# A change to a kernel

A Trainium2 kernel in raw Bass. Each change is traced through the code before it is run; then its result is given, and at the end why.

## The inputs

From the reference program:

~~~python
D_MODEL = 1024
BATCH = 1
SEQ = 256
DEPTH = 2
N_MIXERS = 2
N_HGRN_LAYERS = (DEPTH + 1) // 2
N_DSA_LAYERS = DEPTH // 2
HGRN_EXPAND = 128
HGRN_HEADS = D_MODEL // HGRN_EXPAND
HGRN_DK = HGRN_EXPAND
HGRN_DV = D_MODEL // HGRN_HEADS
HGRN_CHUNK = 32
ATT_HEADS = 16
ATT_HEAD_DIM = D_MODEL // ATT_HEADS
ATT_KV_HEADS = 2
ATT_GROUP = ATT_HEADS // ATT_KV_HEADS
IDX_HEADS = 8
IDX_HEAD_DIM = 64
TOPK_MAX = 256
Q_BLOCK = 128
DSA_SPLITS = (ATT_HEADS * ATT_HEAD_DIM, ATT_KV_HEADS * ATT_HEAD_DIM, ATT_KV_HEADS * ATT_HEAD_DIM,
              IDX_HEADS * IDX_HEAD_DIM, IDX_HEAD_DIM, IDX_HEADS)
DSA_IN_WIDTH = sum(DSA_SPLITS)
REL_BUCKETS = 32
REL_MAX_DIST = 128
D_FF = 2816
CONV_WIDTH = 3
EPS = 1e-6
NEG_BIG = -1e30
TINY = 1e-30
N_EVEN = (DEPTH + 1) // 2
N_ODD = DEPTH // 2
N_NORMS = 6
D_FF_2 = ((8 * D_MODEL // 3 + 127) // 128) * 128
FFN_RES = 0.5
SB_HEADS = 8
SB_HEAD_DIM = 64
SB_WIDTH = SB_HEADS * SB_HEAD_DIM
SB_BLOCK = 128
CONV_CH = D_MODEL // 2
def setup_inputs(seed=0):
    out = dict(first_inputs(seed))
    for name, value in second_inputs(seed + 1).items():
        if name != "x":
            out[name + "_2"] = value
    return out
def setup_inputs(seed=0):
    import zlib
    import numpy as np
    out = dict(_drawn_inputs(seed))
    spreads = {}
    factors = {'gla_b_gate_2': 8.0}
    for name, (base, spread) in spreads.items():
        noise = np.random.default_rng([zlib.crc32(name.encode()), seed]).standard_normal(out[name].shape)
        drawn = base * np.exp(spread * noise) if base else spread * noise
        out[name] = __import__('jax').numpy.asarray(drawn.astype(out[name].dtype))
    for name, factor in factors.items():
        out[name] = (out[name] * factor).astype(out[name].dtype)
    return out
~~~

## The kernel

This version passes the check below. Parts that the changes do not touch are left out, as marked.

~~~python
from contextlib import ExitStack
import math
import numpy as np
import concourse.bass as bass
from concourse import mybir
F32 = mybir.dt.float32
F32R = mybir.dt.float32r
BF16 = mybir.dt.bfloat16
U8 = mybir.dt.uint8
ALU = mybir.AluOpType
ACT = mybir.ActivationFunctionType
AX_X = mybir.AxisListType.X
P = 128
D = 1024
SEQ = 256
NTB = SEQ // P
NK = D // P
FF = 2816
SLAB = 256
NF = FF // SLAB
RING = 4
# ... lines 22 to 51 left out
FFN_SLOTS = [(2, 3, 0, 1), (0, 1, 2, 3), (2, 3, 0, 1), (0, 1, 2, 3), (2, 3, 0, 1), (1, 2, 3, 0)]
# ... lines 53 to 76 left out
def group_of(groups, k):
    return next(n for n, g in enumerate(groups) if k in range(NK)[g])
# ... lines 79 to 81 left out
    def __call__(self, sem, more=1):
        self.n[sem] = self.n.get(sem, 0) + more
        return self.n[sem]
class Uses:
# ... lines 86 to 88 left out
    def take(self, slot, dmas=1):
        u = self.uses[slot]
        self.uses[slot] += 1
        self.dmas[slot] += 16 * dmas
        return u, self.dmas[slot]
    def skip(self, slot, n):
        self.uses[slot] += n
        self.dmas[slot] += 16 * n
def build(nc, A, out):
    with ExitStack() as ctx:
        def sb(name, shape, dt=F32):
            return ctx.enter_context(nc.sbuf_tensor(name, shape, dt))
        def sem(name):
            return ctx.enter_context(nc.semaphore(name))
        raw = [sb(f"raw{s}", [P, 2048]) for s in range(RING)]
# ... lines 104 to 111 stand in the diff
        const = sb("const", [P, CONST_COLS])
        level_mask = sb("level_mask", [P, len(LEVELS), P], U8)
        cols = sb("cols", [P, 640])
        small = sb("small", [P, 160])
        arena = sb("arena", [P, 16384])
        ps = ctx.enter_context(nc.psum_tensor("ps", [P, 8, 512], F32))
# ... lines 118 to 135 left out
        ln_std = small[:, 144:146]
        ln_rstd = small[:, 146:148]
        def words(a, n):
            return arena[:, a:a + n]
        proj = words(0, 16 * 512).rearrange("p (s n) -> p s n", n=512)
# ... lines 141 to 146 stand in the diff
        bias_x = words(8192, 16 * 256).rearrange("p (h c) -> p h c", h=ATT_HEADS)
        row_of, row_src, n_rows = {}, [], 0
        for name, src in [
            ("attn_norm", A["attn_norm"].rearrange("l (c p) -> (l c) p", p=P)),
            ("ffn_norm", A["ffn_norm"].rearrange("l (c p) -> (l c) p", p=P)),
# ... lines 152 to 154 left out
            ("ffn_conv_w", A["ffn_conv_w"].rearrange("l k (c p) -> (l k c) p", p=P)),
            ("ffn_conv_b", A["ffn_conv_b"].rearrange("l (c p) -> (l c) p", p=P)),
# ... lines 157 to 162 left out
        ]:
            row_of[name] = n_rows
# ... lines 165 to 177 left out
        def col(name, i=0):
            c = row_of[name] + i
            return cols[:, c:c + 1]
        raw_full = [sem(f"raw_full{s}") for s in range(RING)]
        hi_done = [sem(f"hi_done{s}") for s in range(RING)]
        slab_ready = [sem(f"slab_ready{s}") for s in range(RING)]
        slab_used = [sem(f"slab_used{s}") for s in range(RING)]
# ... lines 185 to 188 left out
        bias_vec_done, bias_out, bias_in = sem("bias_vec_done"), sem("bias_out"), sem("bias_in")
        gain_in, gate_in = sem("gain_in"), sem("gate_in")
        h_half, h_ready, y_gained = sem("h_half"), sem("h_ready"), sem("y_gained")
        rms_sq, rms_eps = sem("rms_sq"), sem("rms_eps")
        eps_set, rms_std = sem("eps_set"), sem("rms_std")
# ... lines 194 to 200 stand in the diff
        conv_done = [sem(f"conv_done{b}") for b in range(2)]
        silu_done = [sem(f"silu_done{b}") for b in range(2)]
        gt_done = [sem(f"gt_done{b}") for b in range(2)]
        gt_hi = [sem(f"gt_hi{b}") for b in range(2)]
        g_ready = sem("g_ready")
# ... lines 206 to 222 left out
        def col_slab(w, c0, n=SLAB):
            return w[:, bass.ds(c0, n)].rearrange("(c p) n -> p c n", p=P)
        def row_slab(w, r0):
            return w[bass.ds(r0, SLAB), :].rearrange("(c p) n -> p c n", p=P)
# ... lines 227 to 233 left out
        FFNS = [ffn_w[0], ffn_w[1], ffn1_w[0], ffn2_w[0], ffn1_w[1], ffn2_w[1]]
# ... lines 235 to 261 left out
        def hyb_views():
            return dict(
                q=words(0, 1024).rearrange("p (c t) -> p c t", t=SEQ), k_all=words(1024, 1024),
                k=words(1024, 1024).rearrange("p (c t) -> p c t", t=SEQ),
                gate=words(3072, 1024).rearrange("p (s c t) -> p s c t", s=2, t=SEQ),
# ... lines 267 to 282 left out
        def _(sp):
            ring = Uses()
            def load(slot, pieces):
                u, _ = ring.take(slot, len(pieces))
                sp.wait_ge(slab_ready[slot], u + 1)
                for dst, src in pieces:
                    sp.dma_start(dst, src).then_inc(raw_full[slot], 16)
            def load_four_columns(w, c0, n):
                with sp.Fori(0, n) as i:
                    for s in range(RING):
                        sp.wait_ge(slab_ready[s], i + (ring.uses[s] + 1))
                        sp.dma_start(raw_cols(s), col_slab(w, i * (RING * SLAB) + (c0 + s * SLAB))).then_inc(raw_full[s], 16)
# ... lines 295 to 303 left out
            def load_ffn_and_bias(f):
                up, down = FFNS[f]
# ... lines 306 to 321 left out
            def load_ffn(f):
                up, down = FFNS[f]
# ... lines 324 to 329 left out
                with sp.Fori(0, NF - 2) as i:
                    sp.wait_ge(slab_ready[c], i + (ring.uses[c] + 1))
                    sp.dma_start(raw_cols(c), col_slab(up, i * SLAB + 2 * SLAB)).then_inc(raw_full[c], 16)
                    sp.wait_ge(slab_ready[d], i + (ring.uses[d] + 1))
                    sp.dma_start(raw_cols(d), col_slab(up, i * SLAB + (FF + 2 * SLAB))).then_inc(raw_full[d], 16)
                    sp.wait_ge(slab_ready[a], i + (ring.uses[a] + 1))
                    sp.dma_start(raw_rows(a), row_slab(down, i * SLAB + SLAB)).then_inc(raw_full[a], 16)
# ... lines 337 to 382 left out
        def _(pool):
            ring = Uses()
            def low(slot, u):
                pool.wait_ge(hi_done[slot], u + 1)
                pool.tensor_tensor(w_lo[slot][:, :], raw[slot][:, :], w_hi[slot][:, :].bitcast(F32), ALU.subtract)\
                    .then_inc(slab_ready[slot], 1)
# ... lines 389 to 424 left out
            for tb in range(NTB):
# ... lines 426 to 430 left out
                for g in range(0, ATT_HEADS, 4):
                    S = (tb + 1) * P
                    dst = bias_x[:, g:g + 4, :] if tb else dsa["bias_0"][:, g:g + 4, :]
                    pool.tensor_tensor(dst, bias_x[:, g:g + 4, SEQ - S:SEQ],
                                       dsa["mask"][:, tb, 0:S].unsqueeze(1).broadcast_to([P, 4, S]), ALU.add).then_inc(at_bias, 1)
# ... lines 436 to 445 left out
        def _(act):
# ... lines 447 to 451 left out
            def high(slot, u, full):
                act.wait_ge(raw_full[slot], full)
                act.wait_ge(slab_used[slot], u + 1)
                act.activation(w_hi[slot][:, :], raw[slot][:, :], ACT.Copy).then_inc(hi_done[slot], 1)
# ... lines 456 to 466 left out
            def evacuate(s, dst, scale=1.0, func=ACT.Copy, bank=None):
                act.wait_ge(slab_used[s], ring.uses[s] + 1)
                ins = act.activation(dst, ps[:, 4 + s if bank is None else bank, :], func, scale=scale).then_inc(proj_free[s], 1)
# ... lines 470 to 490 left out
            def square_first(tb):
                act.wait_ge(x_in[tb], 16)
                for part in range(2):
                    square_half(tb, part, h[:, tb, part * 512:part * 512 + 512], D ** -0.5)
                root_of_sum(tb)
            def square_product(tb, last, half):
                scale = (2.0 if half else 1.0) * D ** -0.5
                act.wait_ge(y_half, want(y_half))
                square_half(tb, 0, ps[:, 2 * tb, :], scale)
                if tb == 0:
                    act.wait_ge(half_done, want(half_done))
                else:
                    act.wait_ge(slab_used[last], ring.uses[last] + 1)
                square_half(tb, 1, ps[:, 2 * tb + 1, :], scale)
                root_of_sum(tb)
            def split_block(tb, groups, gains):
                before = want(turned, NK // 2) - NK // 2
                for g, gain in zip(groups, gains):
                    act.wait_ge(turned, before + (g.stop + 1) // 2)
                    act.activation(block_chunks(x_hi, tb, g), turned_chunks(tb, g), ACT.Copy, scale=gain).then_inc(x_hi_done, 1)
            def split_normed(tb, name, i):
# ... lines 512 to 518 stand in the diff
                act.wait_ge(slab_used[b_], ring.uses[b_] + 1)
                act.activation(ff_tok[:, 1, :], ps[:, 2, :], ACT.Copy).then_inc(tok_copied, 1)
                a0, c0, d0 = ring.uses[a], ring.uses[c_] - 1, ring.uses[d] - 1
                ma, mc, md = ring.dmas[a], ring.dmas[c_] - 16, ring.dmas[d] - 16
                def up_done(b, i):
                    if i is None:
                        act.wait_ge(tok_turned, 2 * f + b + 1)
                    elif b == 0:
                        act.wait_ge(up_half, i + h0)
                    else:
                        act.wait_ge(slab_used[d], i + (d0 + 1))
                def start_gate(b, i, odd):
                    up_done(b, i)
                    i = 0 if i is None else i
                    bank = ps[:, 4 + 2 * odd + b, :]
                    if conv:
                        for g in range(2):
                            c = i * 2 + (row_of["ffn_conv_w"] + f_conv * 132 + 88 + g * 22 + b)
                            cb = i * 2 + (row_of["ffn_conv_b"] + f_conv * 44 + g * 22 + b)
                            ins = act.activation(ff_c[:, b, g, :], bank[:, g * SEQ:g * SEQ + SEQ], ACT.Identity,
                                                 bias=cols[:, bass.ds(cb, 1)], scale=cols[:, bass.ds(c, 1)])
                        ins.then_inc(conv_in[b], 1)
# ... lines 541 to 548 stand in the diff
                        act.wait_ge(slab_used[a], i + (a0 + 1))
                    dst = x_hi if last else g_hi
                    act.activation(dst[:, b, :], ff_g[:, b, :], ACT.Copy).then_inc(gt_hi[b], 1)
                def body(i, odd):
                    high(c_, i + c0, i * 16 + (mc + 16))
                    start_gate(0, i, odd)
                    start_gate(1, i, odd)
                    if conv:
                        conv_silu(0, i)
                    high(d, i + d0, i * 16 + (md + 16))
                    if conv:
                        conv_silu(1, i)
# ... lines 561 to 587 stand in the diff
            act.dma_start(ident, A["shape_const"][:, IDENT:IDENT + P]).then_inc(first_in, 16)
            p0, t, k, src = row_src[0]
            act.dma_start(rows[p0:p0 + k, t, :], src).then_inc(first_in, 16)
            act.wait_ge(eps_set, 1)
            preload(ACT.Sqrt)
            for tb in range(NTB):
                square_first(tb)
            preload(ACT.Sigmoid)
            def columns(a, z, times):
                act.wait_ge(rows_turned, times)
                act.activation(cols[:, a:z], ps[:, 0:2, :].rearrange("p b n -> p (b n)")[:, a:z], ACT.Copy).then_inc(cols_ready, 1)
# ... lines 599 to 605 left out
            def linear_attention(H, values, gates, groups, gains):
# ... lines 607 to 609 left out
                for s, j in gates:
                    evacuate(s, la["gate"][:, j * 512:j * 512 + 512], func=ACT.Silu)
                    high_one(s)
                preload(ACT.Sqrt)
                for tb in range(NTB):
# ... lines 615 to 618 left out
                    act.activation(head_std[:, tb * H:tb * H + H], head_ssq[:, tb * H:tb * H + H], ACT.Sqrt, scale=H / D,
                                   bias=eps_col).then_inc(la_std, 1)
# ... lines 621 to 623 left out
            for s in range(RING):
                high_one(s)
                act.wait_ge(slab_used[s], ring.uses[s])
# ... lines 627 to 643 left out
            def normed_ffn(f, norm, updates, conv=False, f_conv=0, after_out=True, last=None, half=False, gain=None, first=True):
                a, b_, c_, _ = FFN_SLOTS[f]
# ... lines 646 to 691 left out
            act.wait_ge(slab_used[0], ring.uses[0] + 1)
            for j in range(2):
                half = slice(64 * j, 64 * j + 64)
                ins = act.activation(dsa["k"][half, :, j, :], ps[half, 4, :].rearrange("p (g t) -> p g t", t=SEQ), ACT.Copy,
                                     scale=-64 ** -0.5)
# ... lines 697 to 699 left out
            def exps(n):
# ... lines 701 to 703 left out
                act.activation(logit, logit, ACT.Exp, scale=-1.0,
                               bias=dsa["att_min"][:, n:n + 1], accum_out=dsa["att_sum"][:, n:n + 1]).then_inc(at_exp, 1)
# ... lines 706 to 726 left out
            for l in range(2):
# ... lines 728 to 740 left out
                if l == 0:
# ... lines 742 to 797 left out
                    for c in range(4):
                        act.wait_ge(cv_back, c // 2 + 1)
                        act.activation(hyb["cs"][:, c, :], ps[:, 6 + c // 2, c % 2 * SEQ:c % 2 * SEQ + SEQ], ACT.Silu,
                                       bias=col("conv_ln_b_2", c), scale=col("conv_ln_g_2", c)).then_inc(cv_silu, 1)
# ... lines 802 to 843 left out
        def _(dve):
# ... lines 845 to 853 left out
            def copy_product(s, at, parts=(P, 512), scale=1.0, bank=None):
# ... lines 855 to 857 left out
                dst, src = arena[0:parts[0], at:at + parts[1]], ps[0:parts[0], 4 + s if bank is None else bank, 0:parts[1]]
                dve.tensor_scalar(dst, src, scale, None, ALU.mult).then_inc(proj_free[s], 1)
# ... lines 860 to 862 left out
            def copy_four(n, at):
                with dve.Fori(0, n) as i:
                    for s in range(RING):
                        dve.wait_ge(slab_used[s], i + (used[s] + 2))
                        dve.tensor_copy(arena[:, bass.ds(i * 2048 + (at + s * 512), 512)], ps[:, 4 + s, :]).then_inc(proj_free[s], 1)
# ... lines 868 to 870 left out
            def add_eps(tb, eps):
                dve.wait_ge(rms_sq, want(rms_sq, 2) - 1)
                dve.tensor_scalar(ssq_eps[:, tb:tb + 1], ssq[:, 2 * tb:2 * tb + 1], eps, None, ALU.add).then_inc(rms_eps, 1)
# ... lines 874 to 878 left out
            def split_block(tb, groups, gains):
                for g, gain in zip(groups, gains):
                    if g.start % 2 == 0:
                        dve.wait_ge(x_hi_done, want(x_hi_done, 2 // (g.stop - g.start)))
                    dve.scalar_tensor_tensor(block_chunks(x_lo, tb, g), turned_chunks(tb, g), gain,
                                             block_chunks(x_hi, tb, g).bitcast(F32), ALU.mult, ALU.subtract).then_inc(x_ready, 1)
            def split_normed(tb, name, i):
                split_block(tb, EACH, [col(name, i * NK + c) for c in range(NK)])
            def scaled_block(tb):
                add_eps(tb, EPS)
                r = inverse_rms(tb)
                for half in range(2):
                    at = slice(half * 512, half * 512 + 512)
                    dve.tensor_scalar(xn[:, tb, at], h[:, tb, at], r, None, ALU.mult).then_inc(xn_ready, 1)
            def product_done(tb, last):
                if tb == 0:
                    dve.wait_ge(half_done, want(half_done))
                else:
                    dve.wait_ge(slab_used[last], used[last] + 1)
            def add_block(tb, last):
                for half, done in enumerate((h_half, h_ready)):
# ... lines 900 to 904 left out
                    dve.tensor_tensor(h[:, tb, at], h[:, tb, at], flat(2 * tb + half), ALU.add).then_inc(done, 1)
            def gain_block(tb, last, eps):
                want(y_half)
                def gain(half):
                    at = slice(half * 512, half * 512 + 512)
                    dve.tensor_tensor(xn[:, tb, at], flat(2 * tb + half), gain_row[:, at], ALU.mult).then_inc(y_gained, 1)
# ... lines 911 to 915 left out
            def add_normed_block(tb):
                r = inverse_rms(tb)
                dve.wait_ge(y_gained, want(y_gained, 2))
                for half, done in enumerate((h_half, h_ready)):
                    at = slice(half * 512, half * 512 + 512)
                    dve.scalar_tensor_tensor(h[:, tb, at], xn[:, tb, at], r, h[:, tb, at], ALU.mult, ALU.add).then_inc(done, 1)
            def final_block(tb):
                add_eps(tb, EPS)
                r = inverse_rms(tb)
                for half, done in enumerate((h_half, h_ready)):
                    at = slice(half * 512, half * 512 + 512)
                    dve.scalar_tensor_tensor(h[:, tb, at], h[:, tb, at], r, gain_row[:, at], ALU.mult, ALU.mult).then_inc(done, 1)
# ... lines 928 to 930 left out
            def low_one(slot):
                u, _ = lows.take(slot)
                dve.wait_ge(hi_done[slot], u + 1)
                dve.tensor_tensor(w_lo[slot][:, :], raw[slot][:, :], w_hi[slot][:, :].bitcast(F32), ALU.subtract)\
                    .then_inc(slab_ready[slot], 1)
            def low_part(slot, part):
                at = slice(part * 1024, part * 1024 + 1024)
                if part == 0:
                    u, _ = lows.take(slot)
                    dve.wait_ge(hi_done[slot], u + 1)
                ins = dve.tensor_tensor(w_lo[slot][:, at], raw[slot][:, at], w_hi[slot][:, at].bitcast(F32), ALU.subtract)
                if part == 1:
                    ins.then_inc(slab_ready[slot], 1)
# ... lines 944 to 946 left out
            def residual_ffn(f, norm, out_slots, normed=False, first=True):
                a, b_, _, _ = FFN_SLOTS[f]
                last = out_slots[RING - 1]
                def add(tb):
# ... lines 951 to 966 left out
            def after_ffn(f, norm, normed=False, early=None):
# ... lines 968 to 976 left out
                else:
# ... lines 978 to 987 left out
                    else:
                        add_normed_block(1)
                        split_normed(0, *norm)
                        low_part(d, 1)
                    scaled_block(1)
# ... lines 993 to 1009 stand in the diff
                            def tap(g, k):
                                shift = 2 - k
                                c = i * 2 + (row_of["ffn_conv_w"] + f_conv * 132 + k * 44 + g * 22 + b)
# ... lines 1013 to 1050 stand in the diff
                used[a] += NF
                used[b_] += 2
                used[c_] += NF - 1
                used[d] += NF - 1
            def linear_attention(la, H, dv, groups, gains, value_lows, elsewhere, low_after):
# ... lines 1056 to 1077 left out
                def next_level(n, g):
# ... lines 1079 to 1096 left out
                    dve.tensor_tensor(k_lo, k_lo, by_up, ALU.mult).then_inc(la_factors, 1)
                    if n < len(LEVELS) - 1:
                        dve.tensor_tensor(decay(n + 1, g), lower, upper, ALU.mult).then_inc(la_decay, 1)
                for g in range(2):
                    dve.tensor_tensor(group(qt, g), group(q, g), group(f, g), ALU.mult).then_inc(la_factors, 1)
# ... lines 1102 to 1104 left out
                for n in range(H // 2):
                    dve.wait_ge(la_scores, want(la_scores))
                    dve.tensor_tensor(by_head(scores, n), by_head(flat(n), 0),
                                      ident.unsqueeze(1).broadcast_to([P, 4, P]), ALU.mult).then_inc(la_masked, 1)
# ... lines 1109 to 1119 left out
                gate = la["gate"].rearrange("p (s n) -> p s n", n=512)
                for tb in range(NTB):
                    a, z = tb * H, tb * H + H
                    dve.wait_ge(la_sq, want(la_sq))
                    dve.tensor_reduce(head_ssq[:, a:z], la["sq"][tb].rearrange("p (h d) -> p h d", d=dv), AX_X, ALU.add)\
# ... lines 1125 to 1132 left out
                    for hd in range(H):
                        c = hd * dv
                        ins = dve.scalar_tensor_tensor(
                            xn[:, tb, c:c + dv], ps[:, 2 * tb + c // 512, c % 512:c % 512 + dv], head_rstd[:, a + hd:a + hd + 1],
                            gate[:, c // SLAB, tb * SLAB + c % SLAB:tb * SLAB + c % SLAB + dv], ALU.mult, ALU.mult)
# ... lines 1138 to 1140 left out
            def low_of_banks(n):
                for b in range(n):
                    dve.wait_ge(x_hi_done, want(x_hi_done))
                    dve.tensor_tensor(x_lo[:, 2 * b:2 * b + 2, :].rearrange("p c t -> p (c t)"), ps[:, 4 + b, :],
                                      x_hi[:, 2 * b:2 * b + 2, :].bitcast(F32).rearrange("p c t -> p (c t)"), ALU.subtract)\
                        .then_inc(x_ready, 1)
            for s in range(RING):
                dve.sem_inc(slab_ready[s], 1)
                dve.sem_inc(slab_used[s], 1)
# ... lines 1150 to 1155 stand in the diff
            low_one(0)
            dve.wait_ge(cols_ready, 1)
            for tb in range(NTB):
                split_normed(tb, "attn_norm", 0)
            lows_elsewhere([1, 2, 2, 2])
# ... lines 1161 to 1163 left out
            lb_col = cols[:, row_of["hgrn_lower_bounds"]:row_of["hgrn_lower_bounds"] + NK]
            dve.tensor_tensor(lb_a, lb_col, lb_col, ALU.subtract).then_inc(lb_step, 1)
            dve.wait_ge(lb_step, 2)
            link(dve.reciprocal(lb_a, lb_b))
            link(dve.tensor_tensor(lb_b, lb_b, lb_a, ALU.mult))
            link(dve.tensor_tensor(lb, lb_b, lb_b, ALU.subtract))
            link(dve.tensor_scalar(one_minus_lb, lb, -1.0, 1.0, ALU.mult, ALU.add))
# ... lines 1171 to 1175 left out
            for hd in range(HG_HEADS):
                f = la["f"][:, hd * SEQ:hd * SEQ + SEQ]
                ins = dve.tensor_scalar(f, f, one_minus_lb[:, hd:hd + 1], lb[:, hd:hd + 1], ALU.mult, ALU.add)
# ... lines 1179 to 1202 left out
            dve.wait_ge(slab_used[0], used[0] + 1)
# ... lines 1204 to 1218 left out
            for tb in range(NTB):
                S = (tb + 1) * P
                score = dsa["score"][:, tb, 0:S]
                for hd in range(IDX_HEADS):
# ... lines 1223 to 1226 left out
                    if hd == 0:
                        dve.tensor_scalar(score, r, w, None, ALU.mult).then_inc(ix_acc, 1)
                    else:
                        dve.wait_ge(ix_acc, tb * IDX_HEADS + hd)
                        dve.scalar_tensor_tensor(score, r, w, score, ALU.mult, ALU.add).then_inc(ix_acc, 1)
            low_one(0)
            dve.wait_ge(ix_acc, NTB * IDX_HEADS)
            for tb in range(NTB):
# ... lines 1235 to 1246 left out
                dve.tensor_tensor(diag, diag, const[:, CAUSAL:CAUSAL + P], ALU.subtract).then_inc(at_mask, 1)
            UNITS = NTB * ATT_HEADS
            def logits(n):
# ... lines 1250 to 1256 left out
                bias = bias_x[:, hd, :] if tb else dsa["bias_0"][:, hd, :]
# ... lines 1258 to 1266 left out
            def normalise(tb):
# ... lines 1268 to 1271 left out
                for half in range(2):
                    inv = dsa["att_inv"][:, a + 8 * half:a + 8 * half + 8].unsqueeze(2).broadcast_to([P, 8, 64])
                    dve.tensor_tensor(xn[:, tb, half * 512:half * 512 + 512].rearrange("p (h d) -> p h d", d=64),
                                      flat(4 + half).rearrange("p (h d) -> p h d", d=64), inv, ALU.mult).then_inc(xn_ready, 1)
# ... lines 1276 to 1301 left out
            for l in range(2):
                ffn(False, 0, 2 + 2 * l)
                after_ffn(2 + 2 * l, ("norm_g_2", l * 6 + 2), True, 2 if l == 0 else None)
                if l == 0:
# ... lines 1306 to 1321 left out
                    def convolve(n):
                        for _ in range(n):
# ... lines 1324 to 1326 left out
                            src, dst, w = hyb["pad"][:, c, k:k + SEQ], hyb["co"][:, c, :], col("conv_dw_w_2", k * 4 + c)
# ... lines 1328 to 1451 left out
        def _(pe):
# ... lines 1453 to 1462 left out
            def features(s, bank, a, n, at, fresh=None):
                for k in range(NK):
                    if fresh is not None:
                        pe.wait_ge(x_ready, fresh + max(k + 1, 2 * (bank - 4) + 2))
                    ins = three(ps[0:n, bank, at:at + SEQ], weights(s, k * SLAB + a, n), acts(k), k == 0, k == NK - 1)
                return ins
# ... lines 1469 to 1483 left out
            def project_four(how, n, fresh=None):
                with pe.Fori(0, n) as i:
                    for s in range(RING):
                        pe.wait_ge(slab_ready[s], i + (used[s] + 2))
                        pe.wait_ge(proj_free[s], i + (made[s] + 1))
                        (how(s) if s or fresh is None else how(s, fresh)).then_inc(slab_used[s], 1)
# ... lines 1490 to 1492 left out
            def begin(s):
                pe.wait_ge(slab_ready[s], used[s] + 2)
# ... lines 1495 to 1497 left out
            def project(how, s):
                begin(s)
                how(s).then_inc(slab_used[s], 1)
            def half_token_slab(s, tb, fresh=None, bank=None, before_end=None):
# ... lines 1502 to 1504 left out
                if tb == NTB - 1:
                    ins.then_inc(slab_used[s], 1)
# ... lines 1507 to 1525 left out
            def project_out(slots, need, at={}, ks=range(NK)):
                for tb in range(NTB):
                    for k in ks:
# ... lines 1529 to 1531 left out
                        if tb == 0 and kk == 0:
                            pe.wait_ge(slab_ready[s], used[s] + 2)
# ... lines 1534 to 1541 left out
                        if tb == NTB - 1 and kk == 1:
                            ins.then_inc(slab_used[s], 1)
                for s in slots[ks.start // 2:ks.stop // 2]:
                    used[s] += 1
            def turn_after(tb, split):
                pe.wait_ge(x_ready, split)
# ... lines 1548 to 1554 left out
            def ffn(f, late=False, before_end=lambda: None):
                a, b_, c_, d = FFN_SLOTS[f]
                q0 = f * NF
                x0, x1 = x_new(), x_new()
                def up_tokens(s, tb, at, fresh=None, middle=lambda: None):
                    for k in range(NK):
                        if fresh is not None:
                            pe.wait_ge(x_ready, fresh + k + 1)
                        if k == (NK - 2 if late else NK // 2):
                            middle()
                        ins = three(ps[:, 2 * tb, at:at + SLAB], acts(k, tb * P, P), weights(s, k * SLAB, SLAB),
                                    k == 0, k == NK - 1)
                    return ins
                def turn_tokens(tb):
                    pe.wait_ge(tok_copied, 2 * f + tb + 1)
                    for b in range(2):
                        for g in range(2):
                            c = g * SLAB + b * P
# ... lines 1573 to 1589 stand in the diff
                    return three(ps[:, 2 * tb + half, :], g, weights(s, b * D + half * 512, 512), first and b == 0,
                                 last and b == 1)
                def down(i, first=False):
                    pe.wait_ge(slab_ready[a], i + (used[a] + 3))
                    pe.wait_ge(g_ready, i * 2 + (2 * q0 + 2))
                    for tb in range(NTB):
                        for b in range(2):
                            for half in range(2):
                                ins = down_part(a, tb, b, half, False, first)
                    ins.then_inc(slab_used[a], 1)
                pe.wait_ge(slab_ready[a], used[a] + 2)
                up_tokens(a, 0, 0, x0)
                pe.wait_ge(slab_ready[b_], used[b_] + 2)
                up_tokens(b_, 0, SLAB, None, lambda: turn_block(1)).then_inc(tok_done, 1)
# ... lines 1604 to 1617 stand in the diff
                for tb in range(NTB):
                    for half in range(2):
                        for b in range(2):
                            ins = down_part(a, tb, b, half, False)
                    if tb == NTB - 1:
                        ins.then_inc(slab_used[a], 1)
                    for b in range(2):
                        pe.wait_ge(g_ready, 2 * q0 + 2 * (NF - 1) + b + 1)
# ... lines 1626 to 1631 left out
                    ins.then_inc(half_done if tb == 0 else slab_used[b_], 1)
                used[a] += NF
                used[b_] += 2
                used[c_] += NF - 1
                used[d] += NF - 1
            def linear_attention(la, H, dv, rest, first):
# ... lines 1638 to 1664 left out
                def outputs(tb, within):
                    for hd in range(H):
# ... lines 1667 to 1669 left out
                        if within:
                            ins = pe.matmul(o, la["scores"][:, n * P:n * P + P], v_of(la, tb, hd, dv),
                                            start=c % 512 == 0, stop=tb == 0,
                                            skip_group_check=True)
                        else:
                            ins = pe.matmul(o, la["cross"][:, hd * P:hd * P + P], v_of(la, 0, hd, dv), start=False, stop=True,
                                            skip_group_check=True)
# ... lines 1677 to 1720 left out
            tokens(0, 0, 0, IDX_HEADS + P, 0, [1], x1).then_inc(slab_used[0], 1)
            begin(1)
            features(1, 1, 0, P, 0).then_inc(slab_used[1], 1)
# ... lines 1724 to 1802 left out
            for l in range(2):
                turn_block(0)
                if l == 0:
# ... lines 1806 to 1820 left out
                    def stick_logits(hd):
# ... lines 1822 to 1828 left out
                        for c0 in (0, SEQ):
                            ins = pe.matmul(bank[:, c0:c0 + P], ident, const[:, STRICT:STRICT + P], start=False, stop=False,
                                            skip_group_check=True)
# ... lines 1832 to 1940 left out
~~~

## The check

Each version is built for the chip and then run in the instruction-level simulator with its race detector on. The run must end, and the outputs must be finite and agree with the reference within bounds. A version can fail by a data race, a semaphore race, a deadlock, NaN or inf, wrong values, a read of memory that it has not written, or a refusal by the build. The simulator fills memory that was never written with NaN and refuses most reads of bytes that still belong to an earlier tile.

## Change 1, to the kernel above

~~~diff
--- before.py
+++ after.py
@@ -104,8 +104,8 @@
         w_hi = [sb(f"w_hi{s}", [P, 2048], F32R) for s in range(RING)]
         w_lo = [sb(f"w_lo{s}", [P, 2048], F32R) for s in range(RING)]
         h = sb("h", [P, NTB, D])
-        x_hi = sb("x_hi", [P, NK, SEQ], F32R)
-        x_lo = sb("x_lo", [P, NK, SEQ], F32R)
+        x_pair = sb("x_pair", [P, 2, NK, SEQ], F32R)
+        x_hi, x_lo = x_pair[:, 0, :, :], x_pair[:, 1, :, :]
         xn = sb("xn", [P, NTB, D])
         g_hi = sb("g_hi", [P, 2, SEQ], F32R)
         g_lo = sb("g_lo", [P, 2, SEQ], F32R)
@@ -141,6 +141,7 @@
         ff_c = words(0, 1024).rearrange("p (b g t) -> p b g t", b=2, g=2)
         ff_s = words(1024, 512).rearrange("p (b t) -> p b t", b=2)
         ff_g = words(1536, 512).rearrange("p (b t) -> p b t", b=2)
+        ff_u = words(3072, 1024).rearrange("p (b g t) -> p b g t", b=2, g=2)
         ff_tok = words(2048, 1024).rearrange("p (b n) -> p b n", b=NTB)
         gain_row = words(15360, 1024)
         squares = words(13312, 1024)
@@ -194,7 +195,11 @@
         tok_done, tok_copied, tok_turned = sem("tok_done"), sem("tok_copied"), sem("tok_turned")
         xn_ready, turned, x_hi_done, x_ready = sem("xn_ready"), sem("turned"), sem("x_hi_done"), sem("x_ready")
         proj_free = [sem(f"proj_free{s}") for s in range(RING)]
-        up_half = sem("up_half")
+        gate_half, up_half = sem("gate_half"), sem("up_half")
+        part_sum = [[sem(f"{part}_sum{b}") for b in range(2)] for part in ("gate", "up")]
+        first_tap = [[sem(f"{part}_first_tap{b}") for b in range(2)] for part in ("gate", "up")]
+        mid_tap = [[sem(f"{part}_mid_tap{b}") for b in range(2)] for part in ("gate", "up")]
+        taps_done = [[sem(f"{part}_taps_done{b}") for b in range(2)] for part in ("gate", "up")]
         half_done, y_half = sem("half_done"), sem("y_half")
         conv_in = [sem(f"conv_in{b}") for b in range(2)]
         tap_done = [sem(f"tap_done{b}") for b in range(2)]
@@ -512,7 +517,7 @@
                 split_block(tb, EACH, [col(name, i * NK + c) for c in range(NK)])
             def ffn(conv, f_conv, f):
                 a, b_, c_, d = FFN_SLOTS[f]
-                q0, h0 = f * NF, f * (NF - 1)
+                q0, h0, s0, t0 = f * NF, f * (NF - 1), f * (NF - 2), f_conv * (NF - 2)
                 act.wait_ge(tok_done, f + 1)
                 act.activation(ff_tok[:, 0, :], ps[:, 0, :], ACT.Copy).then_inc(tok_copied, 1)
                 high_one(d)
@@ -541,8 +546,28 @@
                     else:
                         act.activation(ff_s[:, b, :], bank[:, 0:SEQ], ACT.Silu).then_inc(silu_done[b], 1)
                 def conv_silu(b, i):
-                    act.wait_ge(conv_done[b], i + (f_conv * NF + 1))
+                    act.wait_ge(conv_done[b], i + (f_conv * 2 + 1))
                     act.activation(ff_s[:, b, :], ff_c[:, b, 0, :], ACT.Silu).then_inc(silu_done[b], 1)
+                def first_taps(g, i):
+                    for b in range(2):
+                        act.wait_ge(part_sum[g][b], i + s0)
+                        c = i * 2 + (row_of["ffn_conv_w"] + f_conv * 132 + 88 + g * 22 + b)
+                        cb = i * 2 + (row_of["ffn_conv_b"] + f_conv * 44 + g * 22 + b)
+                        act.activation(ff_c[:, b, g, :], ff_u[:, b, g, :], ACT.Identity, bias=cols[:, bass.ds(cb, 1)],
+                                       scale=cols[:, bass.ds(c, 1)]).then_inc(first_tap[g][b], 1)
+                def gates(i):
+                    if conv:
+                        first_taps(0, i)
+                    else:
+                        for b in range(2):
+                            act.wait_ge(part_sum[0][b], i + s0)
+                            act.activation(ff_s[:, b, :], ff_u[:, b, 0, :], ACT.Silu).then_inc(silu_done[b], 1)
+                def ups(i):
+                    if conv:
+                        for b in range(2):
+                            act.wait_ge(taps_done[0][b], i + (t0 - 1))
+                            act.activation(ff_s[:, b, :], ff_c[:, b, 0, :], ACT.Silu).then_inc(silu_done[b], 1)
+                        first_taps(1, i)
                 def split(b, i, last):
                     act.wait_ge(gt_done[b], i + (q0 + 2))
                     if b == 0 and not last:
@@ -561,27 +586,37 @@
                     split(0, i, False)
                     split(1, i, False)
                     high(a, i + a0, i * 16 + (ma + 16))
-                def alone(i, last):
+                def alone(i):
                     for b in range(2):
-                        start_gate(b, i if last else None, 0)
+                        start_gate(b, None, 0)
                     if conv:
                         conv_silu(0, i)
                         conv_silu(1, i)
-                    split(0, i, last)
-                    split(1, i, last)
+                    split(0, i, False)
+                    split(1, i, False)
+                def body_of_sums(i):
+                    gates(i)
+                    high(c_, i + c0, i * 16 + (mc + 16))
+                    ups(i)
+                    high(d, i + d0, i * 16 + (md + 16))
+                    split(0, i, False)
+                    split(1, i, False)
+                    high(a, i + a0, i * 16 + (ma + 16))
                 high(a, a0, ma + 16)
-                alone(0, False)
-                with act.Fori(0, (NF - 3) // 2) as j:
-                    for odd in (1, 0):
-                        body(j * 2 + (2 - odd), odd)
-                body(NF - 2, 1)
+                alone(0)
+                body(1, 1)
+                with act.Fori(0, NF - 3) as j:
+                    body_of_sums(j + 2)
                 ring.skip(a, NF - 1)
                 ring.skip(c_, NF - 2)
                 ring.skip(d, NF - 2)
                 high_one(b_)
                 if f < len(FFNS) - 1:
                     high_one(c_, NEXT_PIECES[f])
-                alone(NF - 1, True)
+                gates(NF - 1)
+                ups(NF - 1)
+                split(0, NF - 1, True)
+                split(1, NF - 1, True)
                 if f < len(FFNS) - 1:
                     high_one(d, NEXT_PIECES[f])
                 preload(ACT.Sqrt)
@@ -993,17 +1028,82 @@
                     split_normed(1, *norm)
             def ffn(conv, f_conv, f):
                 a, b_, c_, d = FFN_SLOTS[f]
-                q0 = f * NF
+                q0, s0, t0 = f * NF, f * (NF - 2), f_conv * (NF - 2)
                 low_one(c_)
                 low_one(d)
                 a0, c0, d0 = lows.uses[a], lows.uses[c_], lows.uses[d]
-                def body(i, odd, last, alone=False):
-                    def low(slot, u):
-                        dve.wait_ge(hi_done[slot], i + u)
-                        dve.tensor_tensor(w_lo[slot][:, :], raw[slot][:, :], w_hi[slot][:, :].bitcast(F32), ALU.subtract)\
-                            .then_inc(slab_ready[slot], 1)
+                def low(slot, u):
+                    dve.wait_ge(hi_done[slot], u)
+                    dve.tensor_tensor(w_lo[slot][:, :], raw[slot][:, :], w_hi[slot][:, :].bitcast(F32), ALU.subtract)\
+                        .then_inc(slab_ready[slot], 1)
+                def gated(i, b, up):
+                    dve.wait_ge(silu_done[b], i + (q0 + 1))
+                    if b == 0:
+                        dve.wait_ge(g_ready, i * 2 + 2 * q0)
+                    dve.tensor_tensor(ff_g[:, b, :], ff_s[:, b, :], up, ALU.mult).then_inc(gt_done[b], 1)
+                def low_of_gated(i, last):
+                    for b in range(2):
+                        dve.wait_ge(gt_hi[b], i + (q0 + 1))
+                        lo, hi = (x_lo, x_hi) if last else (g_lo, g_hi)
+                        dve.tensor_tensor(lo[:, b, :], ff_g[:, b, :], hi[:, b, :].bitcast(F32), ALU.subtract)\
+                            .then_inc(g_ready, 1)
+                def sum_parts(i, g, b):
+                    if g == 0 and b == 0:
+                        dve.wait_ge(gate_half, i + (s0 - 1))
+                    elif g == 0:
+                        dve.wait_ge(slab_used[c_], i + (used[c_] + 1))
+                    elif b == 0:
+                        dve.wait_ge(up_half, i + f * (NF - 1))
+                    else:
+                        dve.wait_ge(slab_used[d], i + (used[d] + 1))
+                    halves_of = ps[:, 4 + 2 * g + b, :].rearrange("p (x t) -> p t x", x=2)
+                    dve.tensor_reduce(ff_u[:, b, g, :], halves_of, AX_X, ALU.add).then_inc(part_sum[g][b], 1)
+                def later_taps(i, g, blocks):
+                    def tap(b, k):
+                        shift = 2 - k
+                        c = i * 2 + (row_of["ffn_conv_w"] + f_conv * 132 + k * 44 + g * 22 + b)
+                        dst = ff_c[:, b, g, shift:SEQ]
+                        return dve.scalar_tensor_tensor(dst, ff_u[:, b, g, 0:SEQ - shift], cols[:, bass.ds(c, 1)], dst,
+                                                        ALU.mult, ALU.add)
+                    for b in blocks:
+                        dve.wait_ge(first_tap[g][b], i + (t0 - 1))
+                        tap(b, 1).then_inc(mid_tap[g][b], 1)
+                    for b in blocks:
+                        dve.wait_ge(mid_tap[g][b], i + (t0 - 1))
+                        tap(b, 0).then_inc(taps_done[g][b], 1)
+                def up_of(i, b):
+                    if conv:
+                        dve.wait_ge(taps_done[1][b], i + (t0 - 1))
+                    return ff_c[:, b, 1, :] if conv else ff_u[:, b, 1, :]
+                def body_of_sums(i):
+                    sum_parts(i, 0, 0)
+                    sum_parts(i, 0, 1)
+                    low(c_, i + c0)
+                    if conv:
+                        later_taps(i, 0, range(2))
+                    sum_parts(i, 1, 0)
+                    sum_parts(i, 1, 1)
+                    if conv:
+                        later_taps(i, 1, range(2))
+                    for b in range(2):
+                        gated(i, b, up_of(i, b))
+                    low(d, i + d0)
+                    low_of_gated(i, False)
+                    low(a, i + (a0 + 1))
+                def last_body(i):
+                    sum_parts(i, 0, 0)
+                    sum_parts(i, 0, 1)
+                    if conv:
+                        later_taps(i, 0, range(2))
+                    for b in range(2):
+                        sum_parts(i, 1, b)
+                        if conv:
+                            later_taps(i, 1, [b])
+                        gated(i, b, up_of(i, b))
+                    low_of_gated(i, True)
+                def body(i, odd, alone=False):
                     if not alone:
-                        low(c_, c0)
+                        low(c_, i + c0)
                     if conv:
                         for b in range(2):
                             bank = ps[:, 4 + 2 * odd + b, :]
@@ -1013,38 +1113,29 @@
                                 dst = ff_c[:, b, g, shift:SEQ]
                                 return dve.scalar_tensor_tensor(dst, bank[:, g * SEQ:g * SEQ + SEQ - shift],
                                                                 cols[:, bass.ds(c, 1)], dst, ALU.mult, ALU.add)
-                            dve.wait_ge(conv_in[b], i + (f_conv * NF + 1))
+                            dve.wait_ge(conv_in[b], i + (f_conv * 2 + 1))
                             tap(0, 1).then_inc(tap_done[b], 1)
                             tap(1, 1).then_inc(tap_done[b], 1)
-                            dve.wait_ge(tap_done[b], i * 2 + (f_conv * NF * 2 + 2))
+                            dve.wait_ge(tap_done[b], i * 2 + (f_conv * 4 + 2))
                             tap(0, 0)
                             tap(1, 0).then_inc(conv_done[b], 1)
                     for b in range(2):
-                        dve.wait_ge(silu_done[b], i + (q0 + 1))
-                        if b == 0:
-                            dve.wait_ge(g_ready, i * 2 + 2 * q0)
-                        up = ff_c[:, b, 1, :] if conv else ps[:, 4 + 2 * odd + b, SEQ:2 * SEQ]
-                        dve.tensor_tensor(ff_g[:, b, :], ff_s[:, b, :], up, ALU.mult).then_inc(gt_done[b], 1)
+                        gated(i, b, ff_c[:, b, 1, :] if conv else ps[:, 4 + 2 * odd + b, SEQ:2 * SEQ])
                     if not alone:
-                        low(d, d0)
-                    for b in range(2):
-                        dve.wait_ge(gt_hi[b], i + (q0 + 1))
-                        lo, hi = (x_lo, x_hi) if last else (g_lo, g_hi)
-                        dve.tensor_tensor(lo[:, b, :], ff_g[:, b, :], hi[:, b, :].bitcast(F32), ALU.subtract)\
-                            .then_inc(g_ready, 1)
+                        low(d, i + d0)
+                    low_of_gated(i, False)
                     if not alone:
-                        low(a, a0 + 1)
+                        low(a, i + (a0 + 1))
                 low_one(a)
-                body(0, 0, False, True)
-                with dve.Fori(0, (NF - 3) // 2) as j:
-                    for odd in (1, 0):
-                        body(j * 2 + (2 - odd), odd, False)
-                body(NF - 2, 1, False)
+                body(0, 0, True)
+                body(1, 1)
+                with dve.Fori(0, NF - 3) as j:
+                    body_of_sums(j + 2)
                 lows.skip(c_, NF - 2)
                 lows.skip(d, NF - 2)
                 lows.skip(a, NF - 2)
                 low_one(b_)
-                body(NF - 1, 0, True, True)
+                last_body(NF - 1)
                 if f < len(FFNS) - 1:
                     low_one(c_)
                     low_part(d, 0)
@@ -1150,6 +1241,8 @@
                 dve.sem_inc(proj_free[s], 1)
             for b in range(2):
                 dve.sem_inc(gt_done[b], 1)
+                for g in range(2):
+                    dve.sem_inc(part_sum[g][b], 1)
             dve.wait_ge(first_in, 2 * 16)
             for tb in range(NTB):
                 scaled_block(tb)
@@ -1573,17 +1666,34 @@
                             ins = pe.transpose(ps[:, 4 + b, g * SEQ + tb * P:g * SEQ + tb * P + P], ff_tok[:, tb, c:c + P], ident)
                         if tb == NTB - 1:
                             ins.then_inc(tok_turned, 1)
-                def up(i, odd, after_first=lambda: None):
-                    pe.wait_ge(slab_ready[c_], i + (used[c_] + 1))
+                def up_one(after_first):
+                    pe.wait_ge(slab_ready[c_], used[c_] + 2)
                     for b in range(2):
-                        pe.wait_ge(gt_done[b], i + q0)
-                        ins = features(c_, 4 + 2 * odd + b, b * P, P, 0)
+                        ins = features(c_, 6 + b, b * P, P, 0)
                         if b == 0:
                             after_first()
                     ins.then_inc(slab_used[c_], 1)
-                    pe.wait_ge(slab_ready[d], i + (used[d] + 1))
-                    features(d, 4 + 2 * odd, 0, P, SEQ).then_inc(up_half, 1)
-                    features(d, 5 + 2 * odd, P, P, SEQ).then_inc(slab_used[d], 1)
+                    pe.wait_ge(slab_ready[d], used[d] + 2)
+                    features(d, 6, 0, P, SEQ).then_inc(up_half, 1)
+                    features(d, 7, P, P, SEQ).then_inc(slab_used[d], 1)
+                def two_sums(s, bank, a):
+                    for k in range(NK):
+                        at = k * SLAB + a
+                        pe.matmul(ps[:, bank, :].rearrange("p (x t) -> p x t", x=2), w_hi[s][:, at:at + P], x_pair[:, :, k, :],
+                                  start=k == 0, stop=False, skip_group_check=True)
+                        ins = pe.matmul(ps[:, bank, 0:SEQ], w_lo[s][:, at:at + P], x_hi[:, k, :], start=False, stop=k == NK - 1,
+                                        skip_group_check=True)
+                    return ins
+                def up_sums(i, second=False):
+                    for g, s in enumerate((c_, d)):
+                        pe.wait_ge(slab_ready[s], i + (used[s] + 1))
+                        for b in range(2):
+                            if second:
+                                pe.wait_ge(gt_done[b], q0 + 2 + g)
+                            else:
+                                pe.wait_ge(part_sum[g][b], i + (f * (NF - 2) - 1))
+                            ins = two_sums(s, 4 + 2 * g + b, b * P)
+                            ins.then_inc(((gate_half, slab_used[c_]), (up_half, slab_used[d]))[g][b], 1)
                 def down_part(s, tb, b, half, last, first=False):
                     hi, lo = (x_hi, x_lo) if last else (g_hi, g_lo)
                     g = (hi[:, b, tb * P:tb * P + P], lo[:, b, tb * P:tb * P + P])
@@ -1604,14 +1714,14 @@
                 up_tokens(a, 1, 0, x1).then_inc(slab_used[a], 1)
                 turn_tokens(0)
                 up_tokens(b_, 1, SLAB).then_inc(slab_used[b_], 1)
-                up(1, 1, lambda: turn_tokens(1))
+                up_one(lambda: turn_tokens(1))
                 down(0, True)
-                with pe.Fori(0, (NF - 3) // 2) as j:
-                    for odd in (1, 0):
-                        i = j * 2 + (2 - odd)
-                        up(i + 1, 1 - odd)
-                        down(i)
-                up(NF - 1, 0)
+                up_sums(2, True)
+                down(1)
+                with pe.Fori(0, NF - 4) as j:
+                    up_sums(j + 3)
+                    down(j + 2)
+                up_sums(NF - 1)
                 pe.wait_ge(slab_ready[a], used[a] + (NF - 2 + 3))
                 pe.wait_ge(g_ready, 2 * q0 + 2 * (NF - 2) + 2)
                 pe.wait_ge(slab_ready[b_], used[b_] + 3)
~~~

### Trace

**Step 1. Inventory, in diff order.**
- `x_hi` and `x_lo` become views of one `x_pair` [128, 2, 8, 256], with unchanged bytes.
- `ff_u` is new, at arena words 3072..4095.
- New semaphores: `gate_half`, and `part_sum`, `first_tap`, `mid_tap` and `taps_done` by part and block.
- ACT: bases `s0` and `t0`; `conv_silu` counts 2 per conv FFN; helpers `first_taps`, `gates`, `ups`. Slabs 0 and 1 keep the old path, 2..9 use `body_of_sums`, and 10 uses `gates`, `ups`, `split`.
- DVE: `sum_parts`, `later_taps`, `gated`, `low_of_gated`, `body_of_sums`, `last_body`; `part_sum` is primed with 1.
- PE: `up_one` into banks 6 and 7, `two_sums`, and `up_sums` into banks 4..7.

**Step 2. Do the bank handoffs count correctly?** NF = 11. Take f = 0.
- `gt_done` is primed with 1. `up_sums(2, True)` waits `gt_done[b] >= q0 + 2 + g`: 2 for banks 4 and 5, meaning body 0 has consumed them, and 3 for banks 6 and 7, meaning body 1 has.
- For i = 3, `part_sum[g][b] >= 2`, which is the priming plus the sum of i = 2. At i = 10 it is 9, meaning the sum of i = 9.
- Each FFN makes sums for i = 2..10, nine, and `s0 = f * 9`. The counts stay aligned for f = 1.
- The banks are reused only after their reader is done.

**Step 3. The DVE waits before the reductions.**
- `gate_half >= i + s0 - 1` gives 1 at i = 2 and 9 at i = 10; nine increments are made.
- `up_half >= i + f*(NF-1)`: `up_one` gives 1 and nine `up_sums` give 9, total 10. At i = 10 the wait is 10.
- `slab_used[d] >= i + used[d] + 1` is used+3 at i = 2, one more than the used+2 that slab 1 leaves. These lines close the cross-engine reads.

**Step 4. Could the new order deadlock?**
- PE holds `up_sums(2)` until body 1 has gated, before `down(1)`. Body 1's `gated` waits `g_ready >= 2`, supplied by body 0, and its `split(0)` waits only for `down(0)`, issued earlier.
- At i = 2, `split(0)` waits for `down(1)`. PE issues that after `up_sums(2)`, and it needs only body 1's lows.
- A middle trip, i = 5: PE runs `up_sums(5)`, then `down(4)`; ACT's split of 5 waits for `down(4)`, whose `g_ready` comes from body 4. There is no cycle.
- Bodies 1..9 make nine high and nine low parts, matching the SP loop of `NF - 2` and the skips.

**Step 5. Are the matmul forms legal and their sums right?** The output has 2 × 256 = 512 fp32, one bank. The first product writes hi·hi and hi·lo with `start` at k = 0, and the second adds lo·hi into columns 0..255, whose written bits are already set. The reduce over `x` adds the two halves. All operands are F32R against F32R, and the reduce output is fp32. Nothing illegal appears.

**Step 6. The conv path.** `first_tap` at i = 2 is waited as `t0 + 1`, and nine are made per conv FFN. `first_taps` waits `part_sum`, and the DVE taps wait `first_tap`, so `ff_u` has landed before a tap reads it. `mid_tap` orders tap 1 before tap 0. `up_of` waits `taps_done[1][b]`. The overwrite of `ff_c[:, b, 1, :]` follows `split`'s wait for `gt_done`. `conv_in` and `conv_done` advance 2 per conv FFN and `tap_done` 4, matching `f_conv * 2` and `f_conv * 4`. This path is ordered.

**Step 7. The non-conv path: who orders `ff_u[:, b, 1, :]`?** It runs, since `ffn(False, 0, 2 + 2 * l)` is called. In `last_body(10)` with conv false, the DVE issues:
- `dve.tensor_reduce(ff_u[:, b, g, :], ...).then_inc(part_sum[g][b], 1)` with g = 1;
- `dve.wait_ge(silu_done[b], i + (q0 + 1))`;
- for b = 0, a wait on `g_ready`;
- `tensor_tensor(ff_g..., ff_s..., ff_u[:, b, 1, :])`.

Does `silu_done` cover the write? ACT's `gates` waits only `part_sum[0][b]`, so it covers g = 0. `g_ready >= 2*i + 2*q0` concerns the previous slab. `up_of` returns without a wait when conv is false. Nothing waits on `part_sum[1][b]` before the read.

The page on VectorE perf modes says that the drain does not make a same-engine read-after-write safe without a semaphore. The kernel guards such pairs elsewhere, as with `dve.wait_ge(ix_acc, ...)`. Here the reader directly follows the writer in the datapath. `body_of_sums` has the same missing wait from i = 2, with one instruction between. The read is unordered.

**Step 8. `split(0, 10, True)` writes `x_hi[:, 0, :]`. Has PE finished with it?** Before the change, `alone(i, True)` ran `start_gate(1, i, 0)`, whose `up_done` waited `slab_used[d]`. That wait has gone from the last slab.
- PE, `up_sums(10)` with g = 1: b = 0 increments `up_half`; b = 1 then reads `x_pair[:, :, 0, :]` at k = 0 and increments `slab_used[d]` only at its end.
- DVE: `sum_parts(10, 1, 0)` needs only `up_half`, then `gated(10, 0)` increments `gt_done[0]`.
- ACT: `gates(10)` waits `part_sum[0]`; `ups(10)` does nothing when conv is false; `split(0)` waits `gt_done[0]`. Its slab wait is skipped by `if b == 0 and not last`, and it writes `x_hi[:, 0, :]`.

The earlier `high_one(b_)` and `high_one(c_)` concern other slots, and `high_one(d)` comes after the splits. PE's last product and this write are therefore unordered. In the conv case, `first_taps(1, ...)` waits `part_sum[1][1]`, which implies `slab_used[d]`. Only the non-conv FFNs are exposed.

**Step 9. `ff_u` placement.** Words 3072..4095 clear `ff_tok`, which ends at 3071. `hyb["gate"]` shares the bytes; its lifetime against the FFNs is in lines left out, so nothing rests on it.

**Step 10. Weighing.** Counts and banks hold, no cycle exists, and the arithmetic is sound. Two unordered pairs remain in the non-conv FFNs: the DVE reduce into `ff_u` against the multiply that reads it, met first at slab 2, and ACT's write of `x_hi` against PE's read at slab 10. Neither depends on data, and the first is missing its wait on every schedule. The forecast is a data race reported in the first non-conv FFN.

Verdict before the run: it fails with a data race (chance of passing: 5 in 100).

### Result

The version failed with a data race.

~~~text
RaceCondition: Single-core race (core 0)
READ(arena) without proper synchronization with prior op WRITE(arena) which is DVE instruction #851, but this READ is only synchronized with DVE instructions through #849.
Prior Instruction I-3791 : DVE TensorReduce wait:S[up_half]>=R[DVE_tmp_3788] out=[dt.float32@arena_set+3328:[[16384, 128], [1, 256]]] in=[dt.float32@ps_set+3072:[[4096, 128], [1, 256], [256, 2]]] op=AluOpType.add axis=AxisListType.X  update:S[up_sum0]++1
Current Instruction I-3806 : DVE TensorTensor wait:S[g_ready]>=R[DVE_tmp_3803] out=[dt.float32@arena_set+1536:[[16384, 128], [1, 256]]] in=[dt.float32@arena_set+1024:[[16384, 128], [1, 256]], dt.float32@arena_set+3328:[[16384, 128], [1, 256]]] op=AluOpType.mult  update:S[gt_done0]++1
~~~

## Trying a fix

Step 7 found this: arena 3328 is 3072 + 256, `ff_u[:, 0, 1, :]`; TensorReduce #851 raises `up_sum0`, and the multiply is synchronized only through #849. `up_of` must wait for that sum. Step 8's unordered `x_hi` write needs PE's last `slab_used[d]` on ACT.

~~~diff
--- before.py
+++ after.py
@@ -571,4 +571,6 @@
                 def split(b, i, last):
                     act.wait_ge(gt_done[b], i + (q0 + 2))
+                    if b == 0 and last:
+                        act.wait_ge(slab_used[d], i + (d0 + 1))
                     if b == 0 and not last:
                         act.wait_ge(slab_used[a], i + (a0 + 1))
@@ -1075,4 +1077,6 @@
                     if conv:
                         dve.wait_ge(taps_done[1][b], i + (t0 - 1))
+                    else:
+                        dve.wait_ge(part_sum[1][b], i + s0)
                     return ff_c[:, b, 1, :] if conv else ff_u[:, b, 1, :]
                 def body_of_sums(i):
~~~

With the priming, `part_sum[1][b]` is `i + s0` after slab i's sum: 2 at slab 2 of the first FFN. The DVE sum precedes the wait, so it cannot block. ACT's `i + (d0 + 1)` is `d0 + 11` at slab 10, the count that the removed `up_done` used, and PE reaches it without needing the split. The remaining risk is the lifetime of `ff_u` in the left-out hybrid code. Chance of passing: 85 in 100.

The patched version passed the check.

The pass confirms that the reported race is gone. The patch cures both pairs by ordering; no run tested the ACT hunk alone, and the patched version was not run on a chip. In the conv FFNs the ACT wait adds nothing, since `first_taps` already implies it; the packed sums stay. The forecast speaks of "the removed `up_done`": the function stays for slabs 0 and 1, and its calls for slabs 2 to 10 went.

## Why change 1 failed

The rule is from the VectorE page: the drain does not make a same-engine read-after-write safe. In the kernel before the change, with `conv` false, `up` was read straight from PSUM, so no such DVE pair existed.

On a chip, the page measures that one intervening DVE op removes the stale read, and the reported loop pair has one. In `last_body` the multiply directly follows its reduce, with no op between, but it reads the whole of `ff_u[:, b, 1, :]` and not just a tail, so harm there stays open; not run.

The trace in hindsight. The forecast was right. Step 7 decided it, on the exact buffer and missing wait. It did not use the page's statement that one intervening DVE op removes the stale read, which separates the loop pair from the adjacent pair in `last_body`. Step 8's second fault was in the failing code but not reported; the patched version adds `act.wait_ge(slab_used[d], i + (d0 + 1))` to `split` and no longer has it. The message does not say which FFN, but the first pair is missing its wait on every schedule, so it is met first in step 10's "first non-conv FFN". Step 9 left the bytes shared with `hyb["gate"]` open, because the deciding lines are left out; the pass shows no fault there in the simulator.

To carry over. When a change makes the reading engine itself fill its operand, check each branch (here conv and non-conv) for a wait that covers that fill, directly or through another engine that waited on it. When a stage's waits are dropped with its old helper, check which of them guarded a later overwrite.
